# A change to a kernel

A Trainium2 kernel in raw Bass. Each change is traced through the code before it is run; then its result is given, and at the end why.

## The inputs

From the reference program:

~~~python
D_MODEL = 1024
BATCH = 1
SEQ = 256
DEPTH = 1
N_MEM = 256
EPS = 1e-6
FOX_HEADS = 8
FOX_HEAD_DIM = 64
FOX_WIDTH = FOX_HEADS * FOX_HEAD_DIM
Q_BLOCK = 128
GDN_HEADS = 4
GDN_HEAD_DIM = 128
GDN_WIDTH = GDN_HEADS * GDN_HEAD_DIM
CONV_WIDTH = 4
CHUNK = 64
MIX_WIDTH = FOX_WIDTH + GDN_WIDTH
IN_PROJ_SIZES = (FOX_WIDTH, FOX_WIDTH, FOX_WIDTH, FOX_HEADS,
                 GDN_WIDTH, GDN_WIDTH, GDN_WIDTH, GDN_WIDTH, GDN_HEADS, GDN_HEADS)
IN_PROJ_WIDTH = sum(IN_PROJ_SIZES)
SPLIT_POINTS = tuple(np.cumsum(IN_PROJ_SIZES)[:-1].tolist())
MEM_HEADS = 4
MEM_HEAD_DIM = D_MODEL // MEM_HEADS
D_FF = 2816
FFN_RESIDUAL_WEIGHT = 0.5
CONV_WIDTH_2 = D_MODEL
CONV_TAPS = 31
DIFF_HEADS = 8
DIFF_HEAD_DIM = 64
DIFF_V_DIM = 2 * DIFF_HEAD_DIM
QK_WIDTH = DIFF_HEADS * 2 * DIFF_HEAD_DIM
ATTN_WIDTH = DIFF_HEADS * DIFF_V_DIM
ROPE_THETA = 500000.0
ROPE_DIM = DIFF_HEAD_DIM // 4
IN_SIZES = (CONV_WIDTH_2, CONV_WIDTH_2, QK_WIDTH, QK_WIDTH, ATTN_WIDTH, D_MODEL, D_MODEL)
def setup_inputs(seed=0):
    out = dict(first_inputs(seed))
    for name, value in second_inputs(seed + 1).items():
        if name != "x":
            out[name + "_2"] = value
    return out
def setup_inputs(seed=0):
    import zlib
    import numpy as np
    out = dict(_drawn_inputs(seed))
    spreads = {}
    factors = {'ffn1_post_norm': 3.338,
     'gdn_out_norm': 3.304,
     'mix_post_norm': 2.901,
     'mem_pre_norm': 3.858,
     'mem_kv_norm': 2.733,
     'mem_post_norm': 3.343,
     'ffn2_pre_norm': 4.346,
     'ffn2_post_norm': 6.842,
     'norm1_g_2': 6.874,
     'conv_dw_b_2': 64.0,
     'conv_ln_g_2': 43.695,
     'conv_ln_b_2': 64.0,
     'b_pw2_2': 64.0,
     'q_norm_g_2': 8.0,
     'k_norm_g_2': 8.0,
     'lambda_q1_2': 64.0,
     'lambda_k1_2': 64.0,
     'lambda_q2_2': 8.0,
     'lambda_k2_2': 8.0,
     'subln_g_2': 39.775,
     'norm2_g_2': 6.784,
     'router_bias_2': 8.0}
    for name, (base, spread) in spreads.items():
        noise = np.random.default_rng([zlib.crc32(name.encode()), seed]).standard_normal(out[name].shape)
        drawn = base * np.exp(spread * noise) if base else spread * noise
        out[name] = __import__('jax').numpy.asarray(drawn.astype(out[name].dtype))
    for name, factor in factors.items():
        out[name] = (out[name] * factor).astype(out[name].dtype)
    return out
~~~

## The kernel

This version passes the check below. Parts that the changes do not touch are left out, as marked.

~~~python
from contextlib import ExitStack
import math
import numpy as np
import concourse.bass as bass
from concourse import mybir
F32 = mybir.dt.float32
F32R = mybir.dt.float32r
I32 = mybir.dt.int32
ALU = mybir.AluOpType
ACT = mybir.ActivationFunctionType
AX = mybir.AxisListType
P = 128
D = 1024
DC = D // P
S = 256
# ... lines 16 to 31 left out
        self.eng, self.own, self.count = eng, own, {}
    def __call__(self, ins, sem=None):
# ... lines 34 to 37 left out
class Queue:
    def __init__(self, eng, full, free):
        self.eng, self.full, self.free, self.n = eng, full, free, 0
    def fill(self):
        if self.n >= 8:
            self.eng.wait_ge(self.free, self.n - 7)
        self.n += 1
        return (self.n - 1) % 8
    def take(self):
        self.n += 1
        self.eng.wait_ge(self.full, self.n)
        return (self.n - 1) % 8
# ... lines 50 to 65 left out
def program(nc, A, out, ctx):
# ... lines 67 to 71 left out
    def sb(name, shape, dt=F32):
        return ctx.enter_context(nc.sbuf_tensor(name, shape, dt))
    ring = [sb(f"ring{i}", [P, SLOT]) for i in range(NS)]
    wide = [r[:, 0:DC * 512].rearrange("p (c n) -> p c n", c=DC) for r in ring]
    down = [r[:, DC * 512:SLOT].rearrange("p (f n) -> p f n", f=2) for r in ring]
    h = sb("h", [P, T, D])
    xn = sb("xn", [P, T, D])
    xT = sb("xT", [P, DC, S])
    ident = sb("ident", [P, P])
    tri1 = sb("tri1", [P, 2 * P])
    tri, ones = tri1[:, 0:P], tri1[:, P:2 * P]
    tri_chunk = sb("tri_chunk", [P, P])
    ones_chunk = sb("ones_chunk", [P, P])
    causal = sb("causal", [P, P])
    causal_chunk = sb("causal_chunk", [P, P])
    levels = sb("levels", [P, LEVELS, P])
    earlier = sb("earlier", [P, 8, 8])
    eps = sb("eps", [P, 1])
    stat = sb("stat", [P, 32])
    sm = sb("sm", [P, 528])
    gainb = [sb(f"gainb{i}", [P, D]) for i in range(2)]
    preg = sb("preg", [P, 5, DC])
    arena = sb("arena", [P, ARENA])
    ps = [ctx.enter_context(nc.psum_tensor(f"bank{i}", [P, 512], F32)) for i in range(8)]
# ... lines 96 to 104 left out
    def carve(start, *shape):
        end = start + int(np.prod(shape))
        assert end <= ARENA, (start, shape)
        return view(arena, start, shape), end
    def every(ap, *shape):
        for _ in shape:
            ap = ap.unsqueeze(1)
        return ap.to_broadcast([ap.shape[0], *shape, ap.shape[-1]])
    def along(ap, n):
        ap = ap.unsqueeze(len(ap.shape))
        return ap.to_broadcast([*ap.shape[:-1], n])
    psum_full, psum_free = sem("psum_full"), sem("psum_free")
# ... lines 117 to 127 left out
    class Pe:
        def __init__(self, eng):
            self.eng, self.q = eng, Queue(eng, psum_full, psum_free)
# ... lines 131 to 136 left out
        def get(self):
            self.sets += 1
            self.eng.wait_ge(operands_set, self.sets)
        def released(self):
            release.append((psum_full, self.q.n))
    class Vec:
        def __init__(self, eng):
            self.eng, self.do = eng, Steps(eng, v_step)
            self.q = Queue(eng, psum_full, psum_free)
            self.outs = self.gains = 0
        def feed(self):
            self.eng.sem_inc(operands_set, 1)
# ... lines 149 to 169 left out
        def get(self):
            self.ins += 1
            self.eng.wait_ge(scalar_in, self.ins)
# ... lines 173 to 201 left out
    def vec_residual(v, banks, weight):
# ... lines 203 to 207 left out
        for t in range(T):
            for n in range(2):
                at = slice(n * 512, (n + 1) * 512)
# ... lines 211 to 215 left out
    def vec_to_features(v, dst, chunks, gain=None, tell=True):
        for c in range(0, chunks, 2):
            b = v.q.take()
            if gain is None:
                v.do(v.eng.tensor_copy(dst[:, c:c + 2, :], view(ps[b], 0, (2, S))), psum_free)
            else:
                for k in range(2):
                    v.do(v.eng.tensor_scalar(dst[:, c + k, :], ps[b][:, k * S:(k + 1) * S],
                                             gain[:, c + k:c + k + 1], None, ALU.mult),
                         psum_free if k else None)
        if tell:
            v.feed()
    def pe_to_features(pe, src, chunks):
        for c in range(0, chunks, 2):
            b = pe.q.fill()
# ... lines 231 to 234 left out
            ins.then_inc(psum_full, 1)
# ... lines 236 to 238 left out
    def pe_tokens(pe, lhs, n=512, bias=None):
        w = wide[pe.slot()]
        for t in range(T):
            b = pe.q.fill()
# ... lines 243 to 247 left out
            ins.then_inc(psum_full, 1)
        pe.released()
    def pe_features(pe, rhs):
        w = wide[pe.slot()]
        for f in range(0, 4, 2):
            b = pe.q.fill()
# ... lines 254 to 258 left out
            ins.then_inc(psum_full, 1)
        pe.released()
# ... lines 261 to 276 left out
    class Sp:
        def __init__(self, eng):
            self.eng, self.block = eng, 0
        def load(self, parts):
# ... lines 281 to 284 left out
            pairs = parts(b % NS)
            assert len(pairs) == LOADS
            for dst, src in pairs:
                self.eng.dma_start(dst, src).then_inc(loaded[b % NS], 16)
# ... lines 289 to 295 left out
    addr = {t: nc.lookup_mloc(x).addr for t, x in (("arena", arena), ("xn", xn), ("xT", xT))}
# ... lines 297 to 307 left out
    x_low = parts_at("x_low", "xT", 0, DC, S)
# ... lines 309 to 318 left out
    def vec_cut_x(v):
        v.do(v.eng.tensor_copy(x_high[:], xT[:]))
        v.do(v.eng.tensor_tensor(x_low[:], xT[:], x_high[:].bitcast(F32), ALU.subtract))
        v.feed()
# ... lines 323 to 430 left out
    def dense(tag, gain_at):
# ... lines 432 to 437 left out
        def vec_part(v):
            vec_norm(v, h)
            v.feed()
            vec_to_features(v, xT, DC, preg[:, gain_at], False)
# ... lines 442 to 448 left out
        def sp_part(sp):
# ... lines 450 to 452 left out
            for i in range(NF):
                at = slice(i * FB, (i + 1) * FB)
# ... lines 455 to 476 left out
    def mixer():
# ... lines 478 to 522 left out
        cw_rows = sb("gdn_tap_rows", [12, 4, P])
        ogain = sb("gdn_gain", [P, GD])
# ... lines 525 to 531 left out
        def pe_part(pe):
# ... lines 533 to 537 left out
            b = pe.q.fill()
            for t in range(T):
                for c in range(DC):
                    ins = mm(ps[b][:, t * 16:(t + 1) * 16], xT[:, c, t * P:(t + 1) * P],
                             w[:, c, 0:16], start=c == 0, stop=c == DC - 1)
            ins.then_inc(psum_full, 1)
            pe.released()
            b = pe.q.fill()
            for i in range(4):
                ins = tr(ps[b][:, 12 * i:12 * i + 12], cw_rows[:, i, :], ident[0:12, 0:12])
            ins.then_inc(psum_full, 1)
            for _ in range(5):
                pe_features(pe, xT)
            for _ in range(2):
                pe_tokens(pe, xT)
            pe.get()
            b = pe.q.fill()
# ... lines 555 to 562 left out
            ins.then_inc(psum_full, 1)
            for hd in range(0, FH, 2):
                b = pe.q.fill()
                for k in range(2):
                    one = fg[:, 0, hd + k:hd + k + 1].to_broadcast([P, P])
                    two = fg[:, 1, hd + k:hd + k + 1].to_broadcast([P, P])
# ... lines 569 to 571 left out
                ins.then_inc(psum_full, 1)
            for t in range(T):
                kw = (t + 1) * P
                for heads in bank_heads(t, FH):
                    b = pe.q.fill()
                    for k, hd in enumerate(heads):
                        r = slice(FD * (hd % 2), FD * (hd % 2 + 1))
# ... lines 579 to 581 left out
                    ins.then_inc(psum_full, 1)
            pe.get()
            for t in range(T):
                for c in range(0, 12, 4):
                    b = pe.q.fill()
# ... lines 587 to 589 left out
                    ins.then_inc(psum_full, 1)
            for t in range(T):
                pe.get()
                blocks = [(hd, k) for hd in range(FH) for k in range(t + 1)]
                for i in range(0, len(blocks), 4):
                    b = pe.q.fill()
# ... lines 596 to 598 left out
                    ins.then_inc(psum_full, 1)
            pe.get()
            for t in range(T):
                b = pe.q.fill()
# ... lines 603 to 607 left out
                ins.then_inc(psum_full, 1)
            for t in range(T):
                b = pe.q.fill()
                for hd in range(GH):
                    ins = mm(ps[b][:, hd * P:(hd + 1) * P],
                             fg[:, t, 8 + hd:9 + hd].to_broadcast([P, P]), tri_chunk[:],
                             start=True, stop=True)
                ins.then_inc(psum_full, 1)
            pe.get()
            for src in (qkv[:, :, 0:4, :], qkv[:, :, 4:8, :], kb, qd):
                for t in range(T):
                    b = pe.q.fill()
                    for hd in range(GH):
                        ins = tr(ps[b][:, hd * P:(hd + 1) * P], src[:, t, hd, :], ident[:])
                    ins.then_inc(psum_full, 1)
            pe.get()
            for rhs in (kbT, qT):
                for t in range(T):
                    b = pe.q.fill()
                    for hd in range(GH):
                        at = slice(t * P, (t + 1) * P)
                        ins = mm(ps[b][:, hd * P:(hd + 1) * P], kT[:, hd, at], rhs[:, hd, at],
                                 start=True, stop=True)
                    ins.then_inc(psum_full, 1)
            def four(lhs, rhs):
                for t in range(T):
                    b = pe.q.fill()
# ... lines 635 to 637 left out
                    ins.then_inc(psum_full, 1)
# ... lines 639 to 648 left out
            for n in range(S // CH):
                t, r0 = n // 2, CH * (n % 2)
                r = slice(r0, r0 + CH)
                at = slice(t * P + r0, t * P + r0 + CH)
                if n:
                    pe.get()
                    b = pe.q.fill()
# ... lines 656 to 658 left out
                    ins.then_inc(psum_full, 1)
                pe.get()
                b = pe.q.fill()
# ... lines 662 to 667 left out
                ins.then_inc(psum_full, 1)
                if n < S // CH - 1:
                    b = pe.q.fill()
# ... lines 671 to 673 left out
                    ins.then_inc(psum_full, 1)
# ... lines 675 to 678 left out
            pe_product(pe, xT)
        def vec_part(v):
# ... lines 681 to 685 left out
            v.feed()
            vec_to_features(v, xT, DC, preg[:, 1])
# ... lines 688 to 720 left out
            for dst in (fv, gz):
                for t in range(T):
                    b = v.q.take()
                    do(cp(dst[:, t, :], ps[b][:]), psum_free)
# ... lines 725 to 733 left out
            v.feed()
# ... lines 735 to 759 left out
            v.feed()
# ... lines 761 to 765 left out
            for t in range(T):
                v.answer()
                v.feed()
# ... lines 769 to 772 left out
            v.feed()
# ... lines 774 to 803 left out
            v.feed()
            for dst in (qT, kT, kbT, qdT):
                for t in range(T):
                    b = v.q.take()
                    do(cp(dst[:, :, t * P:(t + 1) * P], view(ps[b], 0, (GH, P))), psum_free)
            v.feed()
            for dst in (LT, dec):
                for t in range(T):
                    b = v.q.take()
                    do(tt(dst[:, t], view(ps[b], 0, (GH, P)), dec[:, t], ALU.mult), psum_free)
# ... lines 814 to 821 left out
            for k in range(LEVELS):
                for t in range(T):
                    do(tt(Mb[:, t], LT[:, t], every(levels[:, k, :], GH), ALU.mult))
                v.feed()
                four(lambda t, b: cp(T1[:, t], b))
                v.feed()
# ... lines 828 to 833 left out
            v.feed()
            four(lambda t, b: cp(u[:, t], b))
            four(lambda t, b: cp(wT[:, t], b))
            for n in range(S // CH):
                t, r0 = n // 2, CH * (n % 2)
                r = slice(r0, r0 + CH)
                if n:
                    v.feed()
                    b = v.q.take()
                    do(tt(u[r, t], u[r, t], view(ps[b], 0, (GH, P))[r], ALU.subtract), psum_free)
                v.feed()
# ... lines 845 to 863 left out
            v.feed()
            vec_to_features(v, xT, DC)
# ... lines 866 to 917 left out
    def memory():
# ... lines 919 to 931 left out
        def pe_transposes(pe):
# ... lines 933 to 935 left out
            pe.released()
# ... lines 937 to 943 left out
        def act_squares(a):
            rows, normed = mem_rows()
            a.get()
            for t in range(T):
                a.do(a.eng.activation(normed[:, t], rows[:, t], ACT.Square,
# ... lines 949 to 952 left out
        def act_scale(a):
            rows, normed = mem_rows()
            a.get()
            for t in range(T):
                a.do(a.eng.activation(normed[:, t], rows[:, t], ACT.Copy,
# ... lines 958 to 965 left out
        def pe_part(pe):
# ... lines 967 to 975 left out
            for _ in range(2):
                pe_features(pe, xT)
            pe.get()
            for t in range(T):
                for hd in range(0, MH, 2):
                    b = pe.q.fill()
# ... lines 982 to 986 left out
                    ins.then_inc(psum_full, 1)
            for t in range(T):
                pe.get()
                for hd in range(0, MH, 2):
                    b = pe.q.fill()
# ... lines 992 to 996 left out
                    ins.then_inc(psum_full, 1)
            pe.get()
            for c in range(0, DC, 2):
                b = pe.q.fill()
# ... lines 1001 to 1005 left out
                ins.then_inc(psum_full, 1)
            pe.get()
            pe_product(pe, oT)
        def vec_part(v):
            e, do = v.eng, v.do
            vec_norm(v, h)
            v.feed()
            def take(dst, n):
                for c in range(0, DC, 2):
                    b = v.q.take()
                    do(e.tensor_copy(dst[:, c:c + 2, :], view(ps[b], 0, (2, S))), psum_free)
# ... lines 1017 to 1021 left out
            vec_to_features(v, xT, DC, preg[:, 2])
            take(qT, 4)
            v.feed()
# ... lines 1025 to 1033 left out
            for t in range(T):
# ... lines 1035 to 1037 left out
                v.feed()
            for t in range(T):
                for hd in range(0, MH, 2):
                    b = v.q.take()
                    do(e.tensor_copy(
                        softT[:, hd:hd + 2, :, t * P:(t + 1) * P].rearrange(
                            "p h m q -> p (h m) q"), view(ps[b], 0, (4, P))), psum_free)
            v.feed()
            take(oT, 4)
            v.feed()
            vec_product_residual(v, 1.0)
        def act_part(a):
            act_norm(a, h)
            a.get()
            for t in range(T):
                for hd in range(MH):
                    a.do(a.eng.activation(soft[:, t, hd, :], soft[:, t, hd, :], ACT.Exp,
                                          bias=mx[:, t, hd:hd + 1],
                                          accum_out=den[:, t, hd:hd + 1]))
                a.put()
            act_product_norm(a)
        def sp_part(sp):
            for lo in (0, 512):
                sp.project("mem_w_kv", lo)
            for lo in (1024, 1536):
                sp.project("mem_w_kv", lo)
            for lo in (0, 512):
                sp.project("mem_w_q", lo)
            for lo in (0, 512):
                sp.project("mem_w_o", lo, natural=True)
        ahead = dict(pe_transposes=pe_transposes, vec_squares=vec_squares, vec_scale=vec_scale,
                     act_squares=act_squares, act_scale=act_scale, sp_rows=sp_rows,
                     vec_transposed=vec_transposed)
        return (pe_part, vec_part, act_part, sp_part), ahead
# ... lines 1072 to 1110 stand in the diff
            v.do(v.eng.tensor_tensor(xn[:, t], xn[:, t], shift, ALU.add))
        v.feed()
    def vec_gated_product(v, banks, gate):
        for t in range(T):
            for n in range(2):
                at = slice(n * 512, (n + 1) * 512)
                v.do(v.eng.tensor_tensor(xn[:, t, at], banks(t, n)[:], gate[:, at], ALU.mult))
        v.do(v.eng.tensor_tensor(h[:], h[:], xn[:], ALU.add))
    def hybrid():
        TAPS, MAPS, HD, HEADS = 31, 16, 64, 8
        LAMBDA0 = 0.8 - 0.6 * math.exp(0.0)
        u, e = carve(0, DC, TAPS - 1 + S)
        acc, e = carve(e, DC, S)
        qk0 = e
        qk, e = carve(e, 2 * T, MAPS, HD)
        val, e = carve(e, T, D)
        qk_T0 = e
        qT, e = carve(e, HEADS, S)
        kT, e = carve(e, HEADS, S)
        assert e <= BIAS0
        sq = view(arena, qk_T0, (2 * T, MAPS, HD))
        rot_a, rot_b = (view(arena, qk_T0 + i * 512, (2 * T, MAPS, 8)) for i in range(2))
        tap_rows = arena[0:TAPS + 3, qk0 + 2048:qk0 + 2048 + D]
        soft, e = carve(0, MAPS * 3 * P)
        tiles = [soft[:, 0:MAPS * P].rearrange("p (m k) -> p m k", m=MAPS),
                 soft[:, MAPS * P:].rearrange("p (m k) -> p m k", m=MAPS)]
        softT, e = carve(e, 2 * HEADS, P)
        y_attn = qT.rearrange("p c s -> p (c s)").rearrange("p (t n) -> p t n", t=T)
        gate_conv = kT.rearrange("p c s -> p (c s)").rearrange("p (t n) -> p t n", t=T)
        gate_attn = val
        gate_stage, e = carve(0, T, D)
        gate1, e = carve(e, D)
# ... lines 1143 to 1149 left out
        ang, trig, turns = f32s(128, 2, T, 8), f32s(160, 2, T, 8), f32s(192, 2, T, 8)
        pos, lam, mean = f32s(224, T), f32s(226, 4), f32s(230, T)
        var, oss = f32s(232, T), f32s(236, T, HEADS)
        params_E = sb("hybrid_params", [P, 8 * HD + 8])
        pv = lambda lo, n: params_E[:, lo:lo + n]
        dw_b, ln_g, ln_b = (taps[:, :, TAPS + i] for i in range(3))
        qg, kg, lams, sub_g = pv(0, 64), pv(64, 64), pv(128, 256), pv(384, 128)
        inv_freq = pv(512, 8)
        pos_i = sb("positions", [P, T], I32)
        params.extend([(qg, A["q_norm_g_2"][0].partition_broadcast(P)),
                       (kg, A["k_norm_g_2"][0].partition_broadcast(P)),
                       (sub_g, A["subln_g_2"][0].partition_broadcast(P)),
                       (pos_i[:], A["positions_2"][0].rearrange("(t p) -> p t", p=P))])
        params.extend((lams[:, i * HD:(i + 1) * HD], A[n][0].partition_broadcast(P))
                      for i, n in enumerate(("lambda_q1_2", "lambda_k1_2", "lambda_q2_2",
                                             "lambda_k2_2")))
        taps_loaded = sem("tap_rows_loaded")
        conv_step = sem("conv_step")
        THETA, ROT = 500000.0, 16
        def pool_part(eng, g, gains_before):
            if gains_before:
                eng.wait_ge(gain_used, gains_before)
            g(eng.memset(bias_rows, 0.0))
            eng.dma_start(bias_rows[0:6], A["b_ada_2"].rearrange("l (j n) -> (l j) n", j=6))\
               .then_inc(bias_loaded, 16)
            eng.dma_start(bias_rows[6:7], A["b_pw2_2"]).then_inc(bias_loaded, 16)
            eng.dma_start(tap_rows[0:TAPS], A["conv_dw_2"][0]).then_inc(taps_loaded, 16)
            for i, name in enumerate(("conv_dw_b_2", "conv_ln_g_2", "conv_ln_b_2")):
                eng.dma_start(tap_rows[TAPS + i:TAPS + i + 1], A[name]).then_inc(taps_loaded, 16)
        def pe_part(pe):
# ... lines 1180 to 1187 stand in the diff
            b = pe.q.fill()
            for c in range(DC):
                ins = tr(ps[b][:, c * ROWS:(c + 1) * ROWS], tap_rows[:, c * P:(c + 1) * P],
                         ident[0:ROWS, 0:ROWS])
            ins.then_inc(psum_full, 1)
            pe.get()
            for _ in range(4):
                pe_features(pe, xT)
            for _ in range(6):
                pe_tokens(pe, xT)
            pe_product(pe, xT)
            pe.get()
            for t in range(T):
                for c in range(0, DC, 4):
                    b = pe.q.fill()
                    for k in range(4):
                        ins = tr(ps[b][:, k * P:(k + 1) * P], acc[:, c + k, t * P:(t + 1) * P],
                                 ident[:])
                    ins.then_inc(psum_full, 1)
            pe_product(pe, xT)
            pe.get()
            for i in range(2):
                pe_to_features(pe, lambda c, t: qk[:, i * T + t].rearrange(
                    "p m d -> p (m d)")[:, c * P:(c + 1) * P], HEADS)
            pe.get()
            pe_to_features(pe, lambda c, t: convT[:, t, c * P:(c + 1) * P], DC)
            pe.get()
            for n in range(2):
                pe_tokens(pe, acc, bias=(ident[:, 6:7].to_broadcast([P, P]),
                                         bias_rows[:, n * 512:(n + 1) * 512]))
            for t in range(T):
                kw = (t + 1) * P
                for maps in bank_heads(t, MAPS):
                    b = pe.q.fill()
                    for k, m in enumerate(maps):
                        r = slice(HD * (m % 2), HD * (m % 2 + 1))
                        ins = mm(ps[b][:, k * kw:(k + 1) * kw],
                                 qT[r, m // 2, t * P:(t + 1) * P], kT[r, m // 2, 0:kw],
                                 start=True, stop=True)
                    ins.then_inc(psum_full, 1)
            for t in range(T):
                pe.get()
                blocks = [(hd, k) for hd in range(HEADS) for k in range(t + 1)]
                for i in range(0, len(blocks), 4):
                    b = pe.q.fill()
                    for n, (hd, k) in enumerate(blocks[i:i + 4]):
                        ins = tr(ps[b][:, n * P:(n + 1) * P],
                                 tiles[t][:, 2 * hd, k * P:(k + 1) * P], ident[:])
                    ins.then_inc(psum_full, 1)
                pe.get()
                for h0 in range(0, HEADS, 4):
                    b = pe.q.fill()
                    for n in range(4):
                        hd = h0 + n
                        for k in range(t + 1):
# ... lines 1243 to 1249 stand in the diff
            pe_product(pe, xT)
        def vec_part(v):
            e, do = v.eng, v.do
            tt, ts, cp, stt = e.tensor_tensor, e.tensor_scalar, e.tensor_copy, \
                e.scalar_tensor_tensor
            v.ask()
            v.answer()
            v.feed()
            for i in range(8):
                f = float(np.float32(THETA) ** np.float32(-2.0 * i / ROT))
                do(e.memset(inv_freq[:, i:i + 1], f))
            do(cp(pos, pos_i[:]))
            for t in range(T):
                do(ts(ang[:, 0, t], inv_freq, pos[:, t:t + 1], None, ALU.mult))
            do(cp(ang[:, 1], ang[:, 0]))
            do(ts(turns[:, 0], ang[:, 0], 1.0 / (2 * math.pi), None, ALU.mult))
            do(ts(turns[:, 1], ang[:, 1], 1.0 / (2 * math.pi), 0.25, ALU.mult, ALU.add))
            do(ts(turns, turns, 1.5 * 2 ** 23, None, ALU.add))
            do(ts(turns, turns, -1.5 * 2 ** 23, None, ALU.add))
            left = 2 * math.pi
            for bits in (2.0 ** -5, 2.0 ** -15, None):
                part = float(np.float32(left)) if bits is None else round(left / bits) * bits
                left -= part
                do(stt(ang, turns, -part, ang, ALU.mult, ALU.add))
            do(ts(ang[:, 1], ang[:, 1], math.pi / 2, None, ALU.add))
            top = float(np.nextafter(np.float32(math.pi), np.float32(0)))
            do(ts(ang, ang, top, -top, ALU.min, ALU.max))
            for i in range(2):
                a_, b_ = (lams[:, (2 * i + j) * HD:(2 * i + j + 1) * HD] for j in range(2))
                do(tt(a_, a_, b_, ALU.mult))
# ... lines 1280 to 1285 left out
            vec_to_features(v, xT, DC, tell=False)
            b = v.q.take()
            do(cp(taps, view(ps[b], 0, (DC, ROWS))), psum_free)
            v.feed()
# ... lines 1290 to 1313 left out
            for i in range(3):
                for n in range(2):
                    for t in range(T):
                        b = v.q.take()
                        if i < 2:
                            dst = qk[:, i * T + t, n * 8:(n + 1) * 8, :]
                            do(cp(dst, view(ps[b], 0, (8, HD))), psum_free)
# ... lines 1321 to 1325 left out
            v.feed()
# ... lines 1327 to 1343 left out
            v.feed()
# ... lines 1345 to 1367 left out
            v.feed()
# ... lines 1369 to 1373 left out
            v.feed()
            for n in range(2):
                for t in range(T):
                    b = v.q.take()
                    do(cp(convT[:, t, n * 512:(n + 1) * 512], ps[b][:]), psum_free)
            e.wait_ge(gate_stored, 32)
            for t in range(T):
                kw = (t + 1) * P
                for maps in bank_heads(t, MAPS):
                    b = v.q.take()
                    m0 = maps[0]
                    do(cp(tiles[t][:, m0:maps[-1] + 1:2, :], view(ps[b], 0, (len(maps), kw))),
                       psum_free)
                diag = tiles[t][:, :, t * P:kw]
                do(tt(diag, diag, every(causal[:], MAPS), ALU.add))
                do(e.tensor_reduce(mx[:, t], tiles[t], AX.X, ALU.max))
                do(ts(mx[:, t], mx[:, t], -HD ** -0.5, None, ALU.mult))
                v.ask()
            for t in range(T):
                kw = (t + 1) * P
                v.answer()
                do(e.reciprocal(den[:, t], den[:, t]))
                do(ts(den[:, t, 1::2], den[:, t, 1::2], lam[:, 2:3], None, ALU.mult))
                do(tt(tiles[t], tiles[t], along(den[:, t], kw), ALU.mult))
                do(tt(tiles[t][:, 0::2, :], tiles[t][:, 0::2, :], tiles[t][:, 1::2, :], ALU.add))
                v.feed()
                for i in range(0, HEADS * (t + 1), 4):
                    b = v.q.take()
                    do(cp(softT[:, i:i + 4, :], view(ps[b], 0, (4, P))), psum_free)
                v.feed()
                for c in range(0, D, 512):
# ... lines 1405 to 1410 stand in the diff
                do(tt(scratch, heads, heads, ALU.mult))
                do(e.tensor_reduce(oss[:, t], scratch, AX.X, ALU.add))
            v.ask()
            v.answer()
            do(e.reciprocal(oss, oss))
            do(ts(oss, oss, 1.0 - LAMBDA0, None, ALU.mult))
            for t in range(T):
                heads = y_attn[:, t].rearrange("p (h d) -> p h d", h=HEADS)
                do(tt(heads, heads, along(oss[:, t], P), ALU.mult))
                do(tt(heads, heads, every(sub_g, HEADS), ALU.mult))
            e.wait_ge(gate_back, 32)
            do(tt(convT[:], convT[:], gate_conv, ALU.mult))
# ... lines 1423 to 1429 stand in the diff
            vec_gated_product(v, lambda t, n: ps[got[2 * n + t]], gate1)
            v.give_back(4)
            e.sem_inc(arena_free, 1)
        def act_part(a):
            f, do = a.eng.activation, a.do
            a.get()
            do(f(cT[:], cT[:], ACT.Silu))
            a.put()
            a.get()
            do(f(lam[:, 0:2], lam[:, 0:2], ACT.Exp))
            do(f(trig, ang, ACT.Sin))
            a.put()
            act_norm(a, h)
            a.get()
            do(f(u[:, :, TAPS - 1:], u[:, :, TAPS - 1:], ACT.Sigmoid))
            a.put()
            a.get()
            do(f(ss, ss, ACT.Sqrt, bias=eps[:], scale=1.0 / HD))
            a.put()
            gate_to_dram(a, 0)
            a.get()
            for t in range(T):
                do(f(gate_scratch[:], convT[:, t], ACT.Square, accum_out=var[:, t:t + 1]))
            do(f(var, var, ACT.Sqrt, bias=eps[:], scale=1.0 / D))
            a.put()
            gate_to_dram(a, 1)
            a.get()
            for c in range(0, DC, 2):
                bank = a.bank()
                for k in range(2):
# ... lines 1460 to 1480 left out
                for t in range(T):
                    a.do(a.eng.activation(gate_stage[:, t, n * 512:(n + 1) * 512], a.bank()[:],
                                          ACT.Sigmoid))
            a.put()
            a.eng.dma_start(hybrid_gates[i], gate_stage).then_inc(gate_stored, 16)
        gate_scratch = view(arena, qk_T0 + HEADS * S, (D,))
        def sp_part(sp):
            sp_mod(sp, SCALE1)
            sp_mod(sp, SHIFT1)
            for lo in range(0, 7 * D, 512):
                sp.project("w_in_2", lo)
            for lo in (0, 512):
                sp.project("w_pw2_2", lo, natural=True)
            sp_mod(sp, GATE1)
            for lo in (0, 512):
                sp.project("w_out_2", lo)
        return (pe_part, vec_part, act_part, sp_part), pool_part
    if "E" in STAGES:
        STAGE_PARTS["E"], pool_E = hybrid()
    def experts():
        GROUPS, PER, TOP_GROUPS, SCALE = 8, 8, 4, 2.5
        router, e = carve(ff_end, DC, N_EXP)
        gate2 = gainb[(len(gain_order)) % 2][:]
        scale2, e = carve(e, D)
        shift2, e = carve(e, D)
        gates, e = carve(e, T, N_EXP)
        scores, e = carve(e, T, N_EXP)
        choice, e = carve(e, T, N_EXP)
        left, e = carve(e, T, N_EXP)
        best, e = carve(e, T, GROUPS, 8)
# ... lines 1511 to 1516 stand in the diff
        router_loaded, gates_stored = sem("router_loaded"), sem("gates_stored")
        gate_loaded = [sem(f"gate_row_loaded{i}") for i in range(NS)]
        hidden_set = ff_sems("moe")[2]
        NB = N_EXP + 1
        base = []
        def pool_part(eng, g, load_bias):
            if not load_bias:
                eng.wait_ge(arena_free, 1)
            if load_bias:
                g(eng.memset(bias_rows, 0.0))
                eng.dma_start(bias_rows[0:6], A["b_ada_2"].rearrange("l (j n) -> (l j) n", j=6))\
                   .then_inc(bias_loaded, 16)
                eng.dma_start(bias_rows[6:7], A["b_pw2_2"]).then_inc(bias_loaded, 16)
            eng.dma_start(router, weight("w_router_2").rearrange("(p c) n -> p c n", c=DC))\
               .then_inc(router_loaded, 16)
            eng.dma_start(bias64, A["router_bias_2"][0].partition_broadcast(P))\
               .then_inc(router_loaded, 16)
            eng.wait_ge(gates_stored, 16)
            def gate_row(x, slot):
                eng.dma_start(gate_rows[:, slot, :].unsqueeze(1),
                              gates_dram[bass.ds(x, 1), :].partition_broadcast(P))\
                   .then_inc(gate_loaded[slot], 16)
            for x in range(NS):
                gate_row(x, x)
            with eng.Fori(0, N_EXP // NS - 1) as j:
                for i in range(NS):
                    eng.wait_ge(hidden_set, 2 * (NS * j + i + 1) + 2)
                    gate_row(NS * j + NS + i, i)
        def pe_part(pe):
# ... lines 1546 to 1554 stand in the diff
            pe.eng.wait_ge(router_loaded, 32)
            b = pe.q.fill()
            for t in range(T):
                for c in range(DC):
# ... lines 1559 to 1565 stand in the diff
                ins = tr(ps[b][0:N_EXP, t * P:(t + 1) * P], gates[:, t, :], ident[:])
            ins.then_inc(psum_full, 1)
            base.append(pe.block)
            pe_ff(pe, "moe", NB)
        def vec_part(v):
            e, do = v.eng, v.do
            tt, ts, cp = e.tensor_tensor, e.tensor_scalar, e.tensor_copy
            if "E" not in STAGES:
                v.ask()
                v.answer()
# ... lines 1576 to 1593 stand in the diff
            v.ask()
            v.answer()
            e.wait_ge(router_loaded, 32)
            do(tt(choice, scores, every(bias64, T), ALU.add))
            for t in range(T):
                for g_ in range(GROUPS):
                    do(e.max(best[:, t, g_, :], choice[:, t, g_ * PER:(g_ + 1) * PER]))
            do(tt(gsum, best[:, :, :, 0], best[:, :, :, 1], ALU.add))
            for t in range(T):
                mine, other = along(gsum[:, t], GROUPS), every(gsum[:, t], GROUPS)
                do(tt(more[:, t], other, mine, ALU.is_equal))
                do(tt(more[:, t], more[:, t], earlier[:], ALU.mult))
                do(tt(left[:, t].rearrange("p (a b) -> p a b", a=GROUPS), other, mine, ALU.is_gt))
                do(tt(more[:, t], more[:, t],
                      left[:, t].rearrange("p (a b) -> p a b", a=GROUPS), ALU.add))
            do(e.tensor_reduce(rank, more, AX.X, ALU.add))
            do(ts(rank, rank, TOP_GROUPS - 0.5, NEG, ALU.is_gt, ALU.mult))
            for t in range(T):
                by_group = choice[:, t].rearrange("p (g e) -> p g e", g=GROUPS)
                do(tt(by_group, by_group, along(rank[:, t], PER), ALU.add))
                do(e.max(best[:, t, 0, :], choice[:, t]))
                do(e.match_replace(left[:, t], best[:, t, 0, :], choice[:, t], 2 * NEG))
            do(tt(left, left, choice, ALU.not_equal))
            do(tt(gates, scores, left, ALU.mult))
            do(e.tensor_reduce(total, gates, AX.X, ALU.add))
# ... lines 1619 to 1627 stand in the diff
            vec_cut_x(v)
            e.wait_ge(gates_stored, 16)
            vec_ff(v, "moe", NB, base[0], gate_loaded)
            vec_gated_product(v, ff_bank, gate2)
        def act_part(a):
            if "E" not in STAGES:
                a.get()
                a.do(a.eng.activation(cT[:], cT[:], ACT.Silu))
                a.put()
            act_norm(a, h)
            a.get()
            a.do(a.eng.activation(scores, left, ACT.Sigmoid))
            a.put()
            a.get()
            a.eng.dma_start(gates_dram, gatesT[0:N_EXP]).then_inc(gates_stored, 16)
            a.eng.wait_ge(gates_stored, 16)
            act_ff(a, "moe", NB, base[0])
        def sp_part(sp):
            sp_mod(sp, SCALE2)
            sp_mod(sp, SHIFT2)
            sp_mod(sp, GATE2)
            gu = A["w_exp_gu_2"].rearrange("l e (p c) n -> (l e) p c n", c=DC)
            dn = A["w_exp_down_2"].rearrange("l e (f p) n -> (l e) p f n", p=P)
            def parts(x):
                return lambda s: [
                    (wide[s][:, 0:4, :].unsqueeze(1),
                     gu[bass.ds(x, 1), :, 0:4, :].rearrange("e p c n -> p e c n")),
                    (wide[s][:, 4:8, :].unsqueeze(1),
                     gu[bass.ds(x, 1), :, 4:8, :].rearrange("e p c n -> p e c n")),
                    (down[s].unsqueeze(1), dn[bass.ds(x, 1)].rearrange("e p f n -> p e f n"))]
            sg = weight("w_sh_gu_2").rearrange("(p c) n -> p c n", c=DC)
# ... lines 1659 to 1661 left out
            for b in range(1, NS):
                sp.load(parts(b - 1))
            low_set = ff_weight_sems("moe")[1]
            with sp.eng.Fori(0, N_EXP // NS - 1) as j:
                for i in range(NS):
                    sp.eng.wait_ge(low_set[2], NS * j + i + 1)
                    s = (base[0] + i) % NS
                    for dst, src in parts(NS * j + NS + i - 1)(s):
                        sp.eng.dma_start(dst, src).then_inc(loaded[s], 16)
            sp.block += N_EXP - NS
            sp.load(parts(N_EXP - 1))
# ... lines 1673 to 1689 left out
        eng.wait_ge(consts, 1)
        eng.wait_ge(x_loaded, 16)
        eng.wait_ge(gains_loaded, 16 * PRE_GAINS)
        for i, (_, vec_part, _, _) in enumerate(stages):
            if i == min(1, len(stages) - 1):
                eng.wait_ge(consts, 2)
                eng.wait_ge(params_loaded, 16 * (len(params) - PRE_GAINS))
            vec_part(v)
        v.ask()
    @block.scalar
    def _(eng):
        a = Act(eng)
        for i, (dst, src) in enumerate(params):
            eng.dma_start(dst, src, allow_slow_non_contiguous=True)\
               .then_inc(gains_loaded if i < PRE_GAINS else params_loaded, 16)
        eng.wait_ge(consts, 1)
        for i, (_, _, act_part, _) in enumerate(stages):
            if i == min(1, len(stages) - 1):
                eng.wait_ge(consts, 2)
                eng.wait_ge(params_loaded, 16 * (len(params) - PRE_GAINS))
            act_part(a)
        a.get()
        eng.dma_start(out.rearrange("b (t p) d -> p (b t) d", p=P), h[:]).then_inc(out_done, 16)
        eng.wait_ge(out_done, 16)
    @block.gpsimd
    def _(eng):
        g = Steps(eng, g_step)
        def select(ap, pattern, base, mult, op, fill):
            g(eng.affine_select(out=ap, in_=ap, pattern=pattern, compare_op=op, fill=fill,
                                base=base, channel_multiplier=mult))
# ... lines 1720 to 1725 stand in the diff
        g(eng.memset(tri1[:], 1.0))
        select(tri, [[1, P]], 0, -1, ALU.is_ge, 0.0)
        g(eng.memset(tri_chunk[:], 1.0))
        select(tri_chunk[:], [[1, P]], 0, -1, ALU.is_ge, 0.0)
        g(eng.memset(tri_chunk[half, rest], 0.0))
        g(eng.memset(ones_chunk[:], 0.0))
        g(eng.memset(ones_chunk[half, half], 1.0))
        g(eng.memset(ones_chunk[rest, rest], 1.0))
        g(eng.memset(causal[:], 0.0))
        select(causal[:], [[-1, P]], 0, 1, ALU.is_ge, NEG)
        g(eng.memset(causal_chunk[:], 0.0))
        select(causal_chunk[:], [[1, P]], 0, -1, ALU.is_ge, NEG)
        g(eng.memset(causal_chunk[half, rest], NEG))
        g(eng.memset(earlier[:], 1.0))
        select(earlier[:], [[1, 8], [-1, 8]], 0, 0, ALU.is_gt, 0.0)
        g(eng.memset(levels[:], 0.0))
        for k in range(LEVELS):
            w = 1 << k
            part = levels[:, k, :].rearrange("p (i c) -> p i c", c=2 * w)[:, :, w:2 * w]
            g(eng.memset(part, 1.0))
            select(part, [[-2 * w, P // (2 * w)], [0, w]], 0, 1, ALU.is_ge, 0.0)
            select(part, [[2 * w, P // (2 * w)], [0, w]], w, -1, ALU.is_gt, 0.0)
        eng.sem_inc(consts, 1)
        for k, name in enumerate(gain_order):
            if k >= 2:
                eng.wait_ge(gain_used, k - 1)
            eng.dma_start(gainb[k % 2][:], A[name][0].partition_broadcast(P))\
               .then_inc(gain_loaded[k % 2], 16)
        if "E" in STAGES:
            pool_E(eng, g, gain_order.index("norm1_g_2"))
# ... lines 1756 to 1776 left out
~~~

## The check

Each version is built for the chip and then run in the instruction-level simulator with its race detector on. The run must end, and the outputs must be finite and agree with the reference within bounds. A version can fail by a data race, a semaphore race, a deadlock, NaN or inf, wrong values, a read of memory that it has not written, or a refusal by the build. The simulator fills memory that was never written with NaN and refuses most reads of bytes that still belong to an earlier tile.

## Change 1, to the kernel above

~~~diff
--- before.py
+++ after.py
@@ -1072,39 +1072,56 @@
     STAGE_PARTS["C"], MEM = memory()
     SHIFT1, SCALE1, GATE1, SHIFT2, SCALE2, GATE2 = range(6)
     cT = sb("cT", [P, DC])
+    parts_E = xT[:, 0:4, :].rearrange("p (n k) s -> p n (k s)", n=2)
+    group_heads = sb("group_heads", [P, 1])
     BIAS0 = ARENA - D
     bias_rows, _ = carve(BIAS0, D)
     bias_loaded = sem("bias_rows_loaded")
     arena_free = sem("stage_E_left_arena")
     if "E" in STAGES or "F" in STAGES:
         params.append((cT[:], A["c_2"][0].rearrange("(p c) -> p c", c=DC)))
-    def pe_mod(pe, which, halves=(0, 1)):
+    GROUPS4 = 4
+    def pe_mod(pe, which, parts, halves=(0, 1)):
         for n in halves:
             w = wide[pe.slot()]
             b = pe.q.fill()
             for c in range(DC):
-                pe.eng.matmul(ps[b][:], cT[:, c:c + 1].to_broadcast([P, P]), w[:, c, :],
-                              start=c == 0, stop=False)
+                k = c % GROUPS4
+                rows = slice(32 * k, 32 * (k + 1))
+                ins = pe.eng.matmul(ps[b][rows, :], cT[:, c:c + 1].to_broadcast([P, 32]),
+                                    w[:, c, :], start=c < GROUPS4, stop=c >= DC - GROUPS4)
+            ins.then_inc(psum_full, 1)
+            pe.released()
+        for n in halves:
+            pe.get()
+            b = pe.q.fill()
             pe.eng.matmul(ps[b][:], ident[:, which:which + 1].to_broadcast([P, P]),
-                          bias_rows[:, n * 512:(n + 1) * 512], start=False, stop=True)\
-                  .then_inc(psum_full, 1)
-            pe.released()
+                          bias_rows[:, n * 512:(n + 1) * 512], start=True, stop=False)
+            pe.eng.matmul(ps[b][:], group_heads[:].to_broadcast([P, P]), parts[:, n, :],
+                          start=False, stop=True).then_inc(psum_full, 1)
+    def vec_mod_parts(v, parts, halves=(0, 1)):
+        for n in halves:
+            b = v.q.take()
+            v.do(v.eng.tensor_copy(parts[:, n, :], ps[b][:]), psum_free)
+            v.feed()
     def sp_mod(sp, which):
         for n in range(2):
             sp.project("w_ada_2", which * D + n * 512)
-    def vec_mod(v, dst):
+    def vec_mod(v, dst, parts):
+        vec_mod_parts(v, parts)
         for n in range(2):
             b = v.q.take()
             v.do(v.eng.tensor_copy(dst[:, n * 512:(n + 1) * 512], ps[b][:]), psum_free)
     def vec_ada_norm(v, scale, shift):
         vec_norm(v, h)
         g = v.gain()
+        vec_mod_parts(v, parts_E)
         for n in range(2):
             at = slice(n * 512, (n + 1) * 512)
             b = v.q.take()
             v.do(v.eng.scalar_tensor_tensor(scale[:, at], ps[b][:], 1.0, g[:, at],
                                             ALU.add, ALU.mult), psum_free)
-        vec_mod(v, shift)
+        vec_mod(v, shift, parts_E)
         v.eng.sem_inc(gain_used, 1)
         for t in range(T):
             v.do(v.eng.tensor_tensor(xn[:, t], xn[:, t], scale, ALU.mult))
@@ -1180,8 +1197,8 @@
             mm, tr = pe.eng.matmul, pe.eng.transpose
             pe.get()
             pe.eng.wait_ge(bias_loaded, 32)
-            pe_mod(pe, SCALE1)
-            pe_mod(pe, SHIFT1)
+            pe_mod(pe, SCALE1, parts_E)
+            pe_mod(pe, SHIFT1, parts_E)
             pe.get()
             pe_to_features(pe, strided(xn), DC)
             pe.eng.wait_ge(taps_loaded, 64)
@@ -1243,7 +1260,7 @@
                             ins = mm(ps[b][:, n * P:(n + 1) * P], softT[:, (t + 1) * hd + k, :],
                                      val[:, k, hd * P:(hd + 1) * P], start=k == 0, stop=k == t)
                     ins.then_inc(psum_full, 1)
-            pe_mod(pe, GATE1)
+            pe_mod(pe, GATE1, parts_E)
             pe.get()
             pe_to_features(pe, strided(y_attn), DC)
             pe.get()
@@ -1405,6 +1422,7 @@
                     b = v.q.take()
                     do(cp(y_attn[:, t, c:c + 512], ps[b][:]), psum_free)
             v.ask()
+            vec_mod(v, gate1, parts_E)
             for t in range(T):
                 heads = y_attn[:, t].rearrange("p (h d) -> p h d", h=HEADS)
                 scratch = gate_stage[:, t].rearrange("p (h d) -> p h d", h=HEADS)
@@ -1423,7 +1441,6 @@
             do(tt(y_attn, y_attn, gate_attn, ALU.mult))
             do(tt(y_attn, y_attn, convT[:], ALU.add))
             v.feed()
-            vec_mod(v, gate1)
             vec_to_features(v, xT, DC, tell=False)
             v.feed()
             got = [v.q.take() for _ in range(4)]
@@ -1511,6 +1528,7 @@
         more, e = carve(e, T, GROUPS, GROUPS)
         gatesT, e = carve(e, S)
         bias64, e = carve(e, N_EXP)
+        parts_F, e = carve(e, 2, 512)
         assert e <= BIAS0
         gsum, rank, total = view(sm, 0, (T, GROUPS)), view(sm, 16, (T, GROUPS)), \
             view(sm, 32, (T,))
@@ -1546,9 +1564,9 @@
             mm, tr = pe.eng.matmul, pe.eng.transpose
             pe.get()
             pe.eng.wait_ge(bias_loaded, 32)
-            pe_mod(pe, SCALE2)
-            pe_mod(pe, SHIFT2)
-            pe_mod(pe, GATE2, (0,))
+            pe_mod(pe, SCALE2, parts_F)
+            pe_mod(pe, SHIFT2, parts_F)
+            pe_mod(pe, GATE2, parts_F, (0,))
             pe.get()
             pe_to_features(pe, strided(xn), DC)
             pe.get()
@@ -1559,7 +1577,7 @@
                     ins = mm(ps[b][:, t * N_EXP:(t + 1) * N_EXP], xT[:, c, t * P:(t + 1) * P],
                              router[:, c, :], start=c == 0, stop=c == DC - 1)
             ins.then_inc(psum_full, 1)
-            pe_mod(pe, GATE2, (1,))
+            pe_mod(pe, GATE2, parts_F, (1,))
             pe.get()
             b = pe.q.fill()
             for t in range(T):
@@ -1576,18 +1594,20 @@
             v.feed()
             vec_norm(v, h)
             g = v.gain()
+            vec_mod_parts(v, parts_F)
             for n in range(2):
                 at = slice(n * 512, (n + 1) * 512)
                 b = v.q.take()
                 do(e.scalar_tensor_tensor(scale2[:, at], ps[b][:], 1.0, g[:, at],
                                           ALU.add, ALU.mult), psum_free)
-            vec_mod(v, shift2)
+            vec_mod(v, shift2, parts_F)
             for t in range(T):
                 do(tt(xn[:, t], xn[:, t], scale2, ALU.mult))
                 do(tt(xn[:, t], xn[:, t], shift2, ALU.add))
-            v.feed()
+            vec_mod_parts(v, parts_F, (0,))
             b = v.q.take()
             do(cp(gate2[:, 0:512], ps[b][:]), psum_free)
+            v.feed()
             vec_to_features(v, xT, DC)
             b = v.q.take()
             do(cp(left, view(ps[b], 0, (T, N_EXP))), psum_free)
@@ -1619,9 +1639,10 @@
             do(e.reciprocal(total, total))
             do(ts(total, total, SCALE, None, ALU.mult))
             do(tt(gates, gates, along(total, N_EXP), ALU.mult))
-            v.feed()
+            vec_mod_parts(v, parts_F, (1,))
             b = v.q.take()
             do(cp(gate2[:, 512:D], ps[b][:]), psum_free)
+            v.feed()
             b = v.q.take()
             do(cp(gatesT[0:N_EXP], ps[b][0:N_EXP, 0:S]), psum_free)
             v.ask()
@@ -1720,6 +1741,9 @@
         half = slice(0, P // 2)
         rest = slice(P // 2, P)
         g(eng.memset(eps[:], EPS))
+        g(eng.memset(group_heads[:], 0.0))
+        for k in range(GROUPS4):
+            g(eng.memset(group_heads[32 * k:32 * k + 1], 1.0))
         g(eng.memset(ident[:], 0.0))
         select(ident[:], [[-1, P]], 0, 1, ALU.not_equal, 1.0)
         eng.sem_inc(consts, 1)
~~~

### Trace

Step 1, hunks in order.
- 1072: `parts_E` is a view of `xT[:, 0:4, :]`; `group_heads` [P,1] is new. `pe_mod` splits eight matmuls over four 32-row slices of a bank, then per half a `pe.get()`, a second `fill` and two matmuls. `vec_mod_parts` does a take, a copy to SBUF and a feed. `vec_mod` and `vec_ada_norm` call it.
- 1180, 1243: E's `pe_mod` calls pass `parts_E`.
- 1405, 1423: `vec_mod(v, gate1, parts_E)` moves to just after the y_attn copies and `v.ask()`.
- 1511: `parts_F` (2,512) is carved last in F.
- 1546, 1559: F's calls pass `parts_F`.
- 1576, 1619: `vec_mod_parts` is added and a `v.feed()` moves behind the gate2 copy, twice.
- 1720: Pool memsets of `group_heads`.

Step 2, first phase of `pe_mod`. c=0: k=0, rows 0:32, start. c=1, 2, 3: rows 32:64, 64:96, 96:128, start each. c=4: rows 0:32, no start, stop; c=7: rows 96:128, stop. Does the start at c=1 erase the open sum of rows 0:32? The Trainium skill's PSUM page says that `first_mm` clears the 2 KiB bank only on the quadrants written, and that groups in different quadrants of one bank are independent. Each group holds two chunks (k and k+4) and opens once. The sums are right.

Step 3, operand legality there. The stationary operand is [128,32], the moving one [128,512], and the output is 32 partitions at 0/32/64/96. The TensorE page puts the column tile at the output's start partition, with 96 among the allowed values. K is the full 128 rows, so there are no row tiles, and the collision rule for different row tiles is not touched. All data is F32. Whether the builder wants an explicit position for start 96 cannot be read from the lines.

Step 4, does `ins.then_inc(psum_full, 1)` on c=7 cover the other three quadrants? The TensorE page says matmuls complete in program order, concurrent tiles included, so one increment on the last is sound.

Step 5, second phase. The bias matmul has start=True over all 128 rows and takes row `which` of `bias_rows` through `ident`. The next has lhsT `group_heads` broadcast to [128,128], ones at partitions 0, 32, 64, 96, so each output row is parts[0]+parts[32]+parts[64]+parts[96]. The 32 rows of a group are equal, so this is the sum over all eight chunks, plus bias. Could 0 times an unwritten row give NaN? Phase one writes all 128 rows and the copy is `ps[b][:]`, so all rows are finite. Values agree but for rounding order.

Step 6, `group_heads`. The Pool writes 0.0 to all, then 1.0 at 32k:32k+1, before the first `eng.sem_inc(consts, 1)`. Partition 32k belongs to the same Q7 core in both memsets, and each goes through `g`. The first reader is E's second phase. PE's own wait on consts is left out, but PE's `pe.get()` follows a Vector feed, and Vector prints `eng.wait_ge(consts, 1)` and 2 before E. Ordered.

Step 7, feeds against gets in E's opening. PE: one get, bias wait, fills S0 S1 (SCALE1 parts), get, fill, get, fill, then the same for SHIFT1, then a get for xn. Vector: feed; `vec_norm`; gain; take, copy, feed; take, copy, feed; two takes into scale; `vec_mod`: two takes with feeds, two takes into shift; xn; feed. That is 1+2+2+1 on both sides, and the takes come in fill order: part0, part1, final0, final1. At most four banks are held, so eight suffice. Vector's work before the first part needs nothing from PE. No cycle.

Step 8, is the copy complete when PE reads it? `v.feed()` is a `sem_inc` behind `v.do(..., psum_free)`. The body of `Steps` is left out, so whether the sequencer waits for that copy's completion cannot be read; the printed `vec_to_features` likewise ends in a `do` with psum_free and a feed. No fault shows in the printed lines.

Step 9, `parts_E` over xT. (n k) with n=2 gives k=2, and 2*256=512 contiguous columns: [P,2,512]. Does an earlier PE read of xT or x_low still run when Vector writes it? Vector writes after taking the SCALE1 bank, and PE completes in order, so earlier PE reads are over. SHIFT1 parts overwrite SCALE1 parts only after both SCALE1 finals were taken. The later `vec_to_features(v, xT, ...)` follows a take of a bank filled after the SHIFT1 finals. All closed by `take`.

Step 10, GATE1. xT's last reader before it is a `pe_product(pe, xT)`, ahead of the qk transposes, scores and attention products whose banks Vector has since taken. Does anything live in xT between? `convT` is added to y_attn after the parts copy, and its definition is left out. It is indexed `[:, t, n*512:(n+1)*512]`, the shape [P,T,D] of xn and not xT's [P,DC,S]. No printed line puts it in xT.

Step 11, `gate1` now written earlier. gate_stage is arena 0..2048, gate1 2048..3072. That lies in `tiles[1]` (2048..6144). Its last readers are the t=1 transposes into softT, whose banks Vector took. softT starts at 6144. ACT's Exp on tiles was answered. The scratch squares go to gate_stage below 2048. The y_attn `v.ask()` precedes the write: what ACT or SP does on it is partly left out, but the `gate_back` loads seemingly serve gate_conv (kT) and gate_attn (val), both far above 3072. The gate_stage store was waited for by `e.wait_ge(gate_stored, 32)`.

Step 12, GATE1 counts. PE after the last product: two part fills, get, fill, get, fill, then get and `pe_to_features(y_attn)`. Vector: two takes with feeds, two takes, then norms, gates and `v.feed()`, then `vec_to_features`. The old call stood after that feed; leaving it there would have crossed the gets, and moving it keeps them in line.

Step 13, F. PE: get; SCALE2; SHIFT2; GATE2 (0): fill, get, fill; get for xn. Vector: parts and feeds for scale and shift, xn, part feed, take gate2, then `v.feed()` for xn. In line. Later PE: get after `vec_to_features`' default feed; logits fill; GATE2 (1): fill, get, fill; get; gates transposes. Vector: take logits, routing, part take and feed, take gate2 upper half, feed, take gatesT. In line; gates were complete before both feeds.

Step 14, `parts_F`. It is carved after bias64, so no earlier offset moves. Growth is 1024 words; `assert e <= BIAS0` cannot be totalled, since ff_end and ARENA are not printed. E's leftover use of those words is over once Vector takes F's first bank: PE is past E, ACT has answered Vector, and Vector has waited for `gate_back`.

Step 15, ring and queue side effects. `pe.released()` records `self.q.n` right after the weight-reading fill, so slots free on the right count, and slot order is unchanged. Six extra fills in E and six in F shift bank numbers by 12, or 4 mod 8, before `pe_ff`. Its banks are left out; the queue is drained there, as Vector takes gatesT before `vec_ff`.

Step 16, weighing. No fault was met. What remains unseen includes the carve total in F, `pe_ff`'s dependence on the bank phase, and the builder's view of start partition 96. The riskiest new access is the write of `parts_E` into xT for GATE1, closed by `b = v.q.take()` in `vec_mod_parts`, which puts PE past every earlier xT read. The forecast is a pass.

Verdict before the run: it passes the check (chance of passing: 82 in 100).

### Result

The version passed the check. It also gave the right result on a Trainium2 chip.

## Why change 1 passed

A near version failed with a data race:

~~~text
RaceCondition: Single-core race (core 0)
READ(xT) without proper synchronization with prior op WRITE(xT) which is DVE instruction #970, but this READ is only synchronized with DVE instructions through #969.
Prior Instruction I-7491 : DVE TensorCopy wait:S[psum_full]>=243 out=[dt.float32@xT_set:[[2048, 128], [1, 512]]] in=[dt.float32@bank2_set:[[512, 128], [1, 512]]]  update:S[psum_free]++1
Current Instruction I-3754 :  PE Matmult out=[dt.float32@bank4_set:[[512, 128], [1, 512]]] in=[dt.float32@xT_set:[[2048, 128], [1, 512]], dt.float32@group_heads_set:[[1, 128], [0, 128]]] start_tensor_calc=False stop_tensor_calc=True tile_size=(128, 128) tile_position=(0, 0)  update:S[psum_full]++1
~~~

From that version to this one:

~~~diff
--- before.py
+++ after.py
@@ -1423,4 +1423,5 @@
                     do(cp(y_attn[:, t, c:c + 512], ps[b][:]), psum_free)
             v.ask()
+            vec_mod(v, gate1, parts_E)
             for t in range(T):
                 heads = y_attn[:, t].rearrange("p (h d) -> p h d", h=HEADS)
@@ -1441,5 +1442,4 @@
             do(tt(y_attn, y_attn, convT[:], ALU.add))
             v.feed()
-            vec_mod(v, gate1, parts_E)
             vec_to_features(v, xT, DC, tell=False)
             v.feed()
~~~

`operands_set` is one counter: each `v.feed()` adds one and each `pe.get()` takes the next, whatever it was meant for. The code decides the case: feeds must come in the order of the gets.

For GATE1, PE fills two parts banks, then does get, final 0, get, final 1, and only then the get for `pe_to_features(pe, strided(y_attn), DC)`.

Here `vec_mod(v, gate1, parts_E)` stands after the y_attn copies, before the feed that follows the addition of `convT`. The last earlier feed, after the softT copies, was spent by the get before the t=1 attention product. So the two feeds inside `vec_mod_parts` are the next two, and the y_attn feed is third.

In the near version the y_attn feed came first and met PE's first GATE1 get. PE could then read `parts[:, 0, :]` while its copy was still outstanding. The message names that pair: DVE #970, a TensorCopy into xT waiting `psum_full>=243`, and a Matmult with group_heads ordered only through #969. Take 243 is bank 242 mod 8 = 2, the bank printed as its source. Two fills later is bank 4, the bank the Matmult writes.

The trace in hindsight. The forecast was right. Step 12 decided it: it counts the GATE1 gets and says the old call place "would have crossed the gets", which is what the near version's message shows.

Step 6 is false in "Partition 32k belongs to the same Q7 core in both memsets". Cores are counted from the operand's start partition: the full memset writes partitions 32, 64 and 96 on cores 2, 4 and 6, the one-partition memsets on core 0. Only k=0 matches. The order rests on `g`, whose body is left out.

Step 8 rested on the left-out `Steps`, step 10 on where `convT` lies, steps 14 and 15 on the F total and `pe_ff`. The pass settles start partition 96 for the build and the F assert.

To carry over. When a block with its own feeds is added to a stage that hands over through one counting semaphore, line up every feed with every get in order. Equal totals do not help if an older feed stands in front of the new ones.
